# A change to a kernel

A Trainium2 kernel in Tile. Each change is traced through the code before it is run; then its result is given, and at the end why.

## The reference

~~~python
import math
import jax, jax.numpy as jnp
from jax import lax
import numpy as np
D_MODEL = 1024
BATCH = 1
SEQ = 512
DEPTH = 1
N_HEADS = 8
HEAD_DIM = 64
V_DIM = 2 * HEAD_DIM
QK_WIDTH = N_HEADS * 2 * HEAD_DIM
ATTN_WIDTH = N_HEADS * V_DIM
LRU_WIDTH = D_MODEL
LRU_BLOCKS = 8
LRU_BLOCK = LRU_WIDTH // LRU_BLOCKS
CONV_WIDTH = 4
LRU_C = 8.0
D_FF = 4 * D_MODEL
N_BUCKETS = 32
MAX_DISTANCE = 128
Q_BLOCK = 128
EPS = 1e-6
IN_WIDTH = 3 * QK_WIDTH // 2 * 0 + QK_WIDTH + QK_WIDTH + ATTN_WIDTH + 2 * LRU_WIDTH + 2 * D_MODEL
kernel_name = 'hybrid_diffattn_rglru_gated_block'
def rmsnorm(x, g):
    x32 = x.astype(jnp.float32)
    y = x32 * lax.rsqrt(jnp.mean(jnp.square(x32), axis=-1, keepdims=True) + EPS)
    return (y * g.astype(jnp.float32)).astype(x.dtype)
def rel_bucket(n):
    max_exact = N_BUCKETS // 2
    n = jnp.maximum(n, 0)
    nf = jnp.maximum(n, 1).astype(jnp.float32)
    large = max_exact + (jnp.log(nf / max_exact) / math.log(MAX_DISTANCE / max_exact)
                         * (N_BUCKETS - max_exact)).astype(jnp.int32)
    large = jnp.minimum(large, N_BUCKETS - 1)
    return jnp.where(n < max_exact, n, large)
def diff_attention(q, k, v, q_g, k_g, rel_bias, lam, subln_g, lambda_init):
    B, S = q.shape[0], q.shape[1]
    q = rmsnorm(q, q_g)
    k = rmsnorm(k, k_g)
    nb = S // Q_BLOCK
    qb = jnp.transpose(q.reshape(B, nb, Q_BLOCK, N_HEADS, 2, HEAD_DIM), (1, 0, 2, 3, 4, 5))
    k_pos = jnp.arange(S, dtype=jnp.int32)
    scale = HEAD_DIM ** -0.5
    bias_tab = rel_bias.astype(jnp.float32)
    def one_block(args):
        q_blk, blk = args
        q_pos = blk * Q_BLOCK + jnp.arange(Q_BLOCK, dtype=jnp.int32)
        rel = q_pos[:, None] - k_pos[None, :]
        bias = jnp.transpose(bias_tab[rel_bucket(rel)], (2, 0, 1))
        logits = jnp.einsum('bqhcd,bkhcd->bhcqk', q_blk, k).astype(jnp.float32) * scale
        logits = logits + bias[None, :, None]
        logits = jnp.where(rel >= 0, logits, -jnp.inf)
        p = jax.nn.softmax(logits, axis=-1)
        attn = p[:, :, 0] - lam * p[:, :, 1]
        return jnp.einsum('bhqk,bkhe->bqhe', attn.astype(v.dtype), v)
    out = lax.map(one_block, (qb, jnp.arange(nb, dtype=jnp.int32)))
    out = jnp.transpose(out, (1, 0, 2, 3, 4)).reshape(B, S, N_HEADS, V_DIM)
    out = rmsnorm(out, subln_g) * (1.0 - lambda_init)
    return out.reshape(B, S, ATTN_WIDTH)
def rg_lru_branch(xr, gr, conv_w, conv_b, w_a, b_a, w_x, b_x, lru_lambda):
    B, S, W = xr.shape
    gate = jax.nn.gelu(gr)
    xpad = jnp.pad(xr, ((0, 0), (CONV_WIDTH - 1, 0), (0, 0)))
    xc = conv_b
    for tap in range(CONV_WIDTH):
        xc = xc + xpad[:, tap:tap + S] * conv_w[tap]
    xblk = xc.reshape(B, S, LRU_BLOCKS, LRU_BLOCK)
    r = jax.nn.sigmoid(jnp.einsum('bsne,nef->bsnf', xblk, w_a) + b_a).reshape(B, S, W)
    i = jax.nn.sigmoid(jnp.einsum('bsne,nef->bsnf', xblk, w_x) + b_x).reshape(B, S, W)
    log_a = -LRU_C * r.astype(jnp.float32) * jax.nn.softplus(-lru_lambda.astype(jnp.float32))
    a = jnp.exp(log_a)
    mult = jnp.sqrt(-jnp.expm1(2.0 * log_a))
    b = mult * (i * xc).astype(jnp.float32)
    def combine(c1, c2):
        a1, b1 = c1
        a2, b2 = c2
        return a1 * a2, a2 * b1 + b2
    _, h = lax.associative_scan(combine, (a, b), axis=1)
    return (h.astype(xr.dtype)) * gate
def setup_inputs(seed: int = 0) -> dict:
    key = jax.random.key(seed)
    ks = jax.random.split(key, 24)
    f32 = jnp.float32
    nrm = lambda k, shape, scale: jax.random.normal(k, shape, f32) * scale
    gain = lambda k, shape: 1.0 + 0.05 * jax.random.normal(k, shape, f32)
    x = jax.random.normal(ks[0], (BATCH, SEQ, D_MODEL), f32)
    u = jax.random.uniform(ks[15], (DEPTH, LRU_WIDTH), f32, minval=0.9, maxval=0.999)
    a0 = u ** (1.0 / LRU_C)
    lru_lambda = jnp.log(a0) - jnp.log1p(-a0)
    return {
        'x': x,
        'norm_mix_g': gain(ks[1], (DEPTH, D_MODEL)),
        'w_in': nrm(ks[2], (DEPTH, D_MODEL, IN_WIDTH), D_MODEL ** -0.5),
        'q_norm_g': gain(ks[3], (DEPTH, HEAD_DIM)),
        'k_norm_g': gain(ks[4], (DEPTH, HEAD_DIM)),
        'lambda_q1': nrm(ks[5], (DEPTH, HEAD_DIM), 0.1),
        'lambda_k1': nrm(ks[6], (DEPTH, HEAD_DIM), 0.1),
        'lambda_q2': nrm(ks[7], (DEPTH, HEAD_DIM), 0.1),
        'lambda_k2': nrm(ks[8], (DEPTH, HEAD_DIM), 0.1),
        'subln_g': gain(ks[9], (DEPTH, V_DIM)),
        'conv_w': nrm(ks[10], (DEPTH, CONV_WIDTH, LRU_WIDTH), CONV_WIDTH ** -0.5),
        'conv_b': nrm(ks[11], (DEPTH, LRU_WIDTH), 0.02),
        'w_rg_a': nrm(ks[12], (DEPTH, LRU_BLOCKS, LRU_BLOCK, LRU_BLOCK), LRU_BLOCK ** -0.5),
        'b_rg_a': nrm(ks[13], (DEPTH, LRU_BLOCKS, LRU_BLOCK), 0.02),
        'w_rg_x': nrm(ks[14], (DEPTH, LRU_BLOCKS, LRU_BLOCK, LRU_BLOCK), LRU_BLOCK ** -0.5),
        'b_rg_x': nrm(ks[16], (DEPTH, LRU_BLOCKS, LRU_BLOCK), 0.02),
        'lru_lambda': lru_lambda,
        'w_proj_attn': nrm(ks[17], (DEPTH, ATTN_WIDTH, D_MODEL), ATTN_WIDTH ** -0.5),
        'w_proj_rnn': nrm(ks[18], (DEPTH, LRU_WIDTH, D_MODEL), LRU_WIDTH ** -0.5),
        'w_out': nrm(ks[19], (DEPTH, D_MODEL, D_MODEL), D_MODEL ** -0.5),
        'norm_mlp_g': gain(ks[20], (DEPTH, D_MODEL)),
        'w_up': nrm(ks[21], (DEPTH, D_MODEL, D_FF), D_MODEL ** -0.5),
        'w_down': nrm(ks[22], (DEPTH, D_FF, D_MODEL), D_FF ** -0.5),
        'rel_bias': nrm(ks[23], (N_BUCKETS, N_HEADS), 0.5),
    }
def reference(x, norm_mix_g, w_in, q_norm_g, k_norm_g, lambda_q1, lambda_k1, lambda_q2, lambda_k2,
              subln_g, conv_w, conv_b, w_rg_a, b_rg_a, w_rg_x, b_rg_x, lru_lambda,
              w_proj_attn, w_proj_rnn, w_out, norm_mlp_g, w_up, w_down, rel_bias):
    B, S, _ = x.shape
    offs = np.cumsum([QK_WIDTH, QK_WIDTH, ATTN_WIDTH, LRU_WIDTH, LRU_WIDTH, D_MODEL]).tolist()
    for l in range(DEPTH):
        lambda_init = 0.8 - 0.6 * math.exp(-0.3 * l)
        h = rmsnorm(x, norm_mix_g[l])
        proj = jnp.einsum('bsd,de->bse', h, w_in[l])
        q, k, v, xr, gr, g_attn, g_rnn = jnp.split(proj, offs, axis=-1)
        q = q.reshape(B, S, N_HEADS, 2, HEAD_DIM)
        k = k.reshape(B, S, N_HEADS, 2, HEAD_DIM)
        v = v.reshape(B, S, N_HEADS, V_DIM)
        lam = (jnp.exp(jnp.sum(lambda_q1[l].astype(jnp.float32) * lambda_k1[l].astype(jnp.float32)))
               - jnp.exp(jnp.sum(lambda_q2[l].astype(jnp.float32) * lambda_k2[l].astype(jnp.float32)))
               + lambda_init)
        attn_out = diff_attention(q, k, v, q_norm_g[l], k_norm_g[l], rel_bias, lam, subln_g[l], lambda_init)
        rnn_out = rg_lru_branch(xr, gr, conv_w[l], conv_b[l], w_rg_a[l], b_rg_a[l],
                                w_rg_x[l], b_rg_x[l], lru_lambda[l])
        y_attn = jnp.einsum('bse,ed->bsd', attn_out, w_proj_attn[l])
        y_rnn = jnp.einsum('bse,ed->bsd', rnn_out, w_proj_rnn[l])
        merged = jax.nn.sigmoid(g_attn) * y_attn + jax.nn.sigmoid(g_rnn) * y_rnn
        x = x + jnp.einsum('bsd,de->bse', merged, w_out[l])
        h2 = rmsnorm(x, norm_mlp_g[l])
        up = jnp.square(jax.nn.relu(jnp.einsum('bsd,df->bsf', h2, w_up[l])))
        x = x + jnp.einsum('bsf,fd->bsd', up, w_down[l])
    return x
_drawn_inputs = setup_inputs
def setup_inputs(seed=0):
    import zlib
    import numpy as np
    out = dict(_drawn_inputs(seed))
    spreads = {}
    factors = {'k_norm_g': 2.701, 'lambda_q1': 64.0, 'lambda_k2': 3.396, 'b_rg_a': 64.0, 'b_rg_x': 39.255}
    for name, (base, spread) in spreads.items():
        noise = np.random.default_rng([zlib.crc32(name.encode()), seed]).standard_normal(out[name].shape)
        drawn = base * np.exp(spread * noise) if base else spread * noise
        out[name] = __import__('jax').numpy.asarray(drawn.astype(out[name].dtype))
    for name, factor in factors.items():
        out[name] = (out[name] * factor).astype(out[name].dtype)
    return out
~~~

## The kernel

This version passes the check below. Parts that the changes do not touch are left out, as marked.

~~~python
# ... lines 1 to 4 stand in the diff
import concourse.tile as tile
from concourse import mybir
from concourse.masks import make_identity
from concourse._compat import with_exitstack
F32 = mybir.dt.float32
F32R = mybir.dt.float32r
I32 = mybir.dt.int32
AF = mybir.ActivationFunctionType
ALU = mybir.AluOpType
AX = mybir.AxisListType
ORDER = mybir.DependencyInfo(mybir.DependencyClass.NoSync, mybir.DependencyReason.DATA)
P = 128
S = 512
DM = 1024
NT = S // P
KT = DM // P
NH = 8
DFF = 4096
EPS = 1e-6
# ... lines 24 to 30 left out
def tile_block(ctx: ExitStack, tc: tile.TileContext, x, w_in, w_rga, w_rgx, w_pa, w_pr, w_o,
# ... lines 32 to 35 left out
    wp = ctx.enter_context(tc.tile_pool(name="wp", bufs=3))
    hp = ctx.enter_context(tc.tile_pool(name="hp", bufs=1))
    sm = ctx.enter_context(tc.tile_pool(name="sm", bufs=4))
# ... lines 39 to 46 left out
    class InOrder:
        def __init__(self, engine):
            self.engine = engine
        def __getattr__(self, op):
            f = getattr(self.engine, op)
            def go(*a, **k):
                ins = f(*a, **k)
                i = ins.ins if hasattr(ins, "ins") else ins
                if self.engine in last:
                    tc.add_manual_dep(i, last[self.engine], ORDER, reason="order")
                last[self.engine] = i.name
                return ins
            return go
    V, A, G, T = InOrder(nc.vector), InOrder(nc.scalar), InOrder(nc.gpsimd), nc.tensor
    def psum(tag):
        return pp.tile([P, 512], F32, tag=tag, name=tag, bufs=nb[tag])
# ... lines 63 to 66 left out
    class Weights:
# ... lines 68 to 75 left out
        def fetch(self):
            while len(self.raw) < min(len(self.reqs), len(self.units) + self.raws):
                src, a = self.reqs[len(self.raw)]
                raw = wp.tile([P, a, 1024 // a], F32, tag="wraw", name="wraw", bufs=2)
                nc.sync.dma_start(raw, src.rearrange("p (k c) -> p k c", k=a))
                self.raw.append(raw)
        def cast(self, late=None):
# ... lines 83 to 86 left out
            raw, a = self.raw[n], self.reqs[n][1]
            hi, lo = weight_pair(self.shift[n])
            A.copy(hi, raw)
            self.units.append((hi, lo))
            def rest():
                V.tensor_tensor(out=lo, in0=raw, in1=hi.bitcast(F32), op=ALU.subtract)
                self.raw[n] = None
                self.fetch()
# ... lines 95 to 101 left out
        def get(self):
            if len(self.units) == self.pos:
                self.cast()
            self.pos += 1
            return self.units[self.pos - 1]
        def free(self):
# ... lines 108 to 112 left out
    def split(hi, lo, src, scale=None):
# ... lines 114 to 119 left out
    def cols_proj(ws, acts, done, by_col=False, nu=2):
        kn = 4 * nu
        going.append(1)
        if by_col:
            us, ps = [ws.get() for _ in range(nu)], []
            for c in range(2):
                cs = slice(c * P, (c + 1) * P)
                ps.append(psum("acc"))
                for k in range(kn):
                    hi, lo = us[k // 4]
# ... lines 130 to 140 left out
        ps = [psum("acc"), psum("acc")]
        for u in range(nu):
            hi, lo = ws.get()
# ... lines 144 to 160 left out
    def fill_in(filler, amount):
        owed[0] += amount
        while owed[0] > 0:
            got = next(filler, None)
# ... lines 165 to 179 left out
        V.tensor_scalar(out=t, in0=ss, scalar1=1.0 / n, scalar2=EPS, op0=ALU.mult, op1=ALU.add)
# ... lines 181 to 184 left out
            self.b = hp.tile([P, 2 * S + 48], F32R, tag="tail", name="tail")[:, :2 * S].rearrange("p (k s) -> p k s", s=S)
# ... lines 186 to 208 left out
    OQ, OK_, OV, OX, OG, OGA, OGR = (j * DM for j in range(7))
# ... lines 210 to 233 left out
    summed = [{p: dp.tile([P, 1024], F32, name=f"up{n}{p}") for p in ("M5", "M7", "M6", "M4")} for n in range(2, 8, 2)]
    def weight_sums(behind):
        t = stg.tile([P, 1024], F32, name="sum")
# ... lines 237 to 249 left out
    def gate_out(dst, j, ps, rb=None):
        u = unit("gate", F32)
        for c in range(2):
            src = ps[c]
            if rb is not None:
                src = u[:, c, :]
# ... lines 256 to 258 left out
    with tc.tile_pool(name="p1", bufs=1) as p1:
# ... lines 260 to 262 left out
        I = InOrder(nc.tensor)
        for n in range(17):
            I.matmul(pw[:, :256], zero[:, :P], zero, start=True, stop=True)
        ssq = p1.tile([P, S], F32, name="ssq")
# ... lines 267 to 286 left out
        ps = [[psum("at"), psum("at")] for z in range(2)]
# ... lines 288 to 301 left out
        def two(k, zs=(0, 1)):
            for z in zs:
                for c in range(2):
                    w = ws[z][k // 4]
                    cs = slice(c * P, (c + 1) * P)
                    mm3(ps[z][c], (w[0][:, k % 4, cs], w[1][:, k % 4, cs]), (hu[0][:, k, :], hu[1][:, k, :]), k == 0, k == KT - 1)
# ... lines 308 to 315 left out
        late = []
# ... lines 317 to 340 left out
    V.tensor_scalar(out=qg, in0=smt[:, C_QG:C_QG + 1], scalar1=0.125, scalar2=None, op0=ALU.mult)
    kg = smt[:, C_KG:C_KG + 1]
    sg = cp.tile([P, 1], F32, name="sg")
    V.tensor_scalar(out=sg, in0=smt[:, C_SG:C_SG + 1], scalar1=1.0 - LAMBDA_INIT, scalar2=None, op0=ALU.mult)
    hb = cp.tile([P, 16], F32, name="hb")
    V.tensor_scalar(out=hb, in0=smt[:, C_BA:C_BA + 16], scalar1=0.5, scalar2=None, op0=ALU.mult)
# ... lines 347 to 352 left out
    wk = es_at.enter_context(tc.tile_pool(name="wk", bufs=1, reuse_waits="tile"))
    t2 = {n: wk.tile([P, 2], F32, name=n) for n in ("ls", "le")}
# ... lines 355 to 358 left out
    def toep_in(h):
        toep[h] = wk.tile([P, S], F32, tag="toep", name="toep", bufs=2)
        t0 = trep[h][0:1, :]
# ... lines 362 to 374 left out
    def bias_table():
# ... lines 376 to 386 left out
        for (c0, n), o in zip(parts, ohs):
            ps = psum("at")
# ... lines 389 to 402 left out
        V.tensor_tensor(out=pv, in0=lv[:, :, 0, :], in1=lv[:, :, 1, :], op=ALU.mult)
        ls, le = t2["ls"], t2["le"]
        V.tensor_reduce(out=ls, in_=pv, axis=AX.X, op=ALU.add)
        A.activation(le, ls, AF.Exp)
        V.scalar_tensor_tensor(out=lneg, in0=le[:, 1:2], scalar=-LAMBDA_INIT, in1=le[:, 0:1], op0=ALU.add, op1=ALU.subtract)
    def softplus():
        lam = smt[:, C_LM:C_LM + KT]
        ab, e, den, s, s2, po, tmp, mx = t8
        V.tensor_scalar(out=mx, in0=lam, scalar1=-1.0, scalar2=0.0, op0=ALU.mult, op1=ALU.max)
        V.memset(po, 1.0 / 17.0)
        A.activation(ab, lam, AF.Abs)
        A.activation(e, ab, AF.Exp, scale=-1.0)
        yield
        V.tensor_scalar(out=den, in0=e, scalar1=2.0, scalar2=None, op0=ALU.add)
# ... lines 417 to 419 left out
        V.tensor_tensor(out=s, in0=e, in1=tmp, op=ALU.mult)
        yield
        V.tensor_tensor(out=s2, in0=s, in1=s, op=ALU.mult)
# ... lines 423 to 428 left out
        V.tensor_tensor(out=tmp, in0=po, in1=s, op=ALU.mult)
        yield
        V.scalar_tensor_tensor(out=den, in0=tmp, scalar=2.0, in1=mx, op0=ALU.mult, op1=ALU.add)
        yield
        V.tensor_scalar(out=sp[:, 0, :], in0=den, scalar1=-4.0, scalar2=None, op0=ALU.mult)
        V.tensor_scalar(out=sp[:, 1, :], in0=den, scalar1=2.0, scalar2=None, op0=ALU.mult)
        yield
    def qkv_pair(j, qk, v):
# ... lines 437 to 455 left out
        def turn(qi, qn, gsc, hh):
            ps = psum("at")
# ... lines 458 to 479 left out
        banks = {o: [] for o in (OQ, OK_, OV)}
        qn = {o: [] for o in (OQ, OK_)}
        pend, half = [], []
        for o, qi, gsc in ((OK_, 1, kg), (OQ, 0, qg), (OV, None, None)):
            for t, cost in enumerate(proj(o, banks[o])):
                half.append(None)
                ready = half.pop(0) if len(half) > 2 else None
# ... lines 487 to 506 left out
    def attention(fills, qks, vs, pads):
# ... lines 508 to 537 left out
        def soft_b(s):
# ... lines 539 to 543 left out
            r2 = sm.tile([P, 1], F32, tag="r2", name="r2")
# ... lines 545 to 547 left out
        def turn(s):
# ... lines 549 to 555 left out
            hi, lo = (pt[z][:, :i + 1, qs] for z in range(2))
            A.copy(hi, tv)
            st["low", s] = lo, tv, hi
        def turn_low(s):
            lo, tv, hi = st["low", s]
# ... lines 561 to 580 left out
        def post_b(h):
            of, sq = st["of", h]
            ps = psum("at")
# ... lines 584 to 604 left out
        def at(step, f, *a):
# ... lines 606 to 642 left out
    def rnn_chunk(j, rp):
# ... lines 644 to 653 left out
        def conv(px):
# ... lines 655 to 667 left out
            def tail():
# ... lines 669 to 688 left out
        def gates(cs):
            for c in cs:
                t = 2 * j + c
                th = []
                for z in range(2):
                    ps = psum("at")
# ... lines 695 to 746 left out
    def y_rnn(mh):
        act = lambda k: (R[k][:, 0, :], R[k][:, 1, :])
        firsts = []
        for j in range(4):
# ... lines 751 to 762 left out
            if j == 1:
                ps = [[psum("acc"), psum("acc")] for _ in firsts]
                for u in range(2):
                    for b, f in zip(ps, firsts):
                        hi, lo = wb.get()
# ... lines 768 to 838 left out
    fin = ctx.enter_context(tc.tile_pool(name="fin", bufs=1, reuse_waits="tile"))
    h2 = fin.tile([P, 16 * 1024 + 64], F32R, name="h2")
    onesr = h2[:, :1]
    h2 = h2[:, 48:48 + 16 * 1024].rearrange("p (r i f s) -> p r i f s", r=2, i=4, f=8)
    x2 = fin.tile([P, KT, S], F32, name="x2")
    for k in range(0, KT, 2):
        nc.sync.dma_start(x2[:, k:k + 2, :], x[:, k * S:(k + 2) * S].rearrange("p (k s) -> p k s", s=S))
    r2 = fin.tile([P, S], F32, name="r2")
    scratch = fin.tile([P, 4, S], F32, tag="us1", name="scratch")
    V.tensor_copy(onesr, ones)
    ssq = scratch[:, 1, :]
    owing, late = [], []
# ... lines 851 to 853 left out
        V.tensor_tensor(out=dst[:, 1], in0=src, in1=dst[:, 0].bitcast(F32), op=ALU.subtract)
# ... lines 855 to 857 left out
    def merged(j):
        def done(ps):
            q = [fin.tile([P, 2, 256], F32, tag=f"q{j % 2 * 2 + c}", name="q") for c in range(2)]
            d = h2[:, :, j]
            for c in range(2):
                t = 2 * j + c
                V.tensor_tensor(out=x2[:, t, :], in0=ps[c], in1=x2[:, t, :], op=ALU.add)
                A.activation(q[c], x2[:, t, :].rearrange("p (u s) -> p u s", u=2), AF.Copy, scale=smt[:, C_G2 + t:C_G2 + t + 1])
# ... lines 866 to 868 left out
            def sums():
                fs = fin.tile([P, 4, 256], F32, tag="fs", name="fs")
                sums_to(fs, *(q[m // 2][:, m % 2] for m in (1, 0, 3, 2)))
                if j == 3:
                    late.append(lambda: hi_part(d[:, :, 4:8], fs))
                else:
                    hi_part(d[:, :, 4:8], fs)
                late.append(lambda: lo_part(d[:, :, 4:8], fs))
            def squares():
                for c in range(2):
                    t = 2 * j + c
                    sq = ssq if t == 0 else scratch[:, 2 + t % 2, :]
                    A.activation(sq, x2[:, t, :], AF.Square)
                    if t:
                        late.append(lambda sq=sq: V.tensor_tensor(out=ssq, in0=ssq, in1=sq, op=ALU.add))
            owing.extend((squares, sums) if j == 3 else (sums, squares))
        return cols_proj(wb, lambda k: mT[k], done)
    FORM = {"M1": 0, "M4": 1, "M2": 2, "M5": 3, "M6": 4, "M7": 5, "M3": 6}
    ACT8 = {"M1": 0, "M4": 3, "M2": 2, "M5": 4, "M6": 5, "M7": 6, "M3": 7}
    BANK = {"M2": "X", "M5": "Z", "M3": "Z"}
    ORDER7 = ("M1", "M5", "M6", "M2", "M7", "M3", "M4")
    every = (0, 1, 2, 3)
    steps = []
    def products(kind, a, order=ORDER7):
        steps.extend((kind, a, p, every) for p in order)
    for d in range(4):
        if d:
            products("up", 2 * d)
# ... lines 897 to 904 stand in the diff
    number = {o: n for n, o in enumerate(ops)}
    class Task:
        def __init__(self, engine, us, go, after, land):
# ... lines 908 to 915 stand in the diff
        return t
    def join(t, *after):
        for x in after:
# ... lines 919 to 925 stand in the diff
    places = ["wp"] * 4 + ["fin"]
    def load_task(what, src):
        def go(tag):
            t = (wp if tag == "wraw" else fin).tile([P, 4, 256], F32, tag=tag, name="raw", bufs=len(buffers[tag]))
            nc.sync.dma_start(t, src.rearrange("p (k c) -> p k c", k=4))
            raw[what] = t
        t = task("SP", 0.1, go, (), LOAD)
        t.raw = what
        users[what] = [t]
        return t
    def cast_task(o, what, after):
        n = number[o]
        def go():
            place = places[n % len(places)]
# ... lines 940 to 953 stand in the diff
    def weight_tasks(kind, a):
        def unit(p, what, *after):
            o = kind, a, p
            casts[o] = cast_task(o, what, after)
            lows[o] = low_task(o, what, (casts[o],))
# ... lines 959 to 965 stand in the diff
            users[y].append(t)
            return t
        if kind == "pl":
            for p in ("b0", "b2", "b1", "b3"):
                unit(p, (kind, a, p), load_task((kind, a, p), w_up[a, int(p[1])]))
        elif kind == "up":
            for p in ORDER7:
                b = {"M1": 0, "M2": 2, "M3": 3}.get(p)
                unit(p, (kind, a, p), load_task((kind, a, p), summed[a // 2 - 1][p] if b is None else w_up[a, b]))
        else:
            b = w_dn[2 * a[0] + a[1]].rearrange("a b p c -> (a b) p c") if kind == "dn" else w_up[a]
            w = [(kind, a, f"b{q}") for q in range(4)]
            l = [load_task(w[q], b[q]) for q in range(4)]
            m1 = unit("M1", w[0], l[0])
            s5 = grow("DVE", w[0], w[1], m1, l[1])
            m5 = unit("M5", w[0], s5)
            s7 = grow("POOL", w[1], w[3], s5, l[3])
            s6 = grow("DVE", w[0], w[3], m5, l[3])
            m6 = unit("M6", w[0], s6)
            s4 = grow("POOL", w[0], w[2], m6, l[2])
            unit("M2", w[2], l[2])
# ... lines 987 to 989 left out
    for kind, a in dict.fromkeys(s[:2] for s in steps):
        weight_tasks(kind, a)
    two = lambda b: b.rearrange("p (u s) -> p u s", u=2)
    one = lambda t: t.rearrange("p (m u) s -> p m u s", m=1)
    made = {}
    def begin(n):
        if forms[n] is None:
            if n % 2:
                t = fin.tile([P, 7168 + 64], F32R, tag="us1", name="us")[:, 48:48 + 7168]
            else:
                t = hp.tile([P, 7168], F32R, tag="hT", name="us")
            forms[n] = t.rearrange("p (r f h s) -> p r f h s", r=2, f=7, h=2)
    def q_tag(n, i):
        return f"q{(0, 2, 1, 3)[i] if n % 2 else i}"
    def quarter(n, i):
        if (n, i) not in quads:
            quads[n, i] = fin.tile([P, 2, 256], F32, tag=q_tag(n, i), name="q")
        return quads[n, i]
    def rest(n, m):
        if (n, "r", m) not in quads:
            quads[n, "r", m] = (fin if m else hp).tile([P, 2, 2, 256], F32, tag="fs" if m else "tail", name="fs")
        return quads[n, "r", m]
    def hi_go(n, f0, f1, src):
        def go():
            begin(n)
            hi_part(forms[n][:, :, f0:f1], src())
        return go
    def lo_go(n, f0, f1, src):
        return lambda: lo_part(forms[n][:, :, f0:f1], src())
    def squared(q, src):
        A.activation(q, src, AF.Relu)
        A.activation(q, q, AF.Square)
    held = {}
    def first_use(tag, t):
        join(t, *held.get(tag, ()))
# ... lines 1025 to 1032 stand in the diff
            made[n, f] = h, l
        if n >= 2:
            join(h, last_of_chunk[n // 2 - 1])
        if n == 1:
            join(h, norm_split)
        return h, l
    def total_task(n, m, *after):
        def go():
            q = [quarter(n, i) for i in range(4)]
            fs = [rest(n, k) for k in range(m // 2 + 1)]
# ... lines 1043 to 1049 stand in the diff
        held.setdefault(tag, []).append(t)
        if m == 3:
            held["tail"].append(t)
        for i in ((0, 2), (1,), (1, 0), (3,))[m]:
            held[q_tag(n, i)].append(t)
        return t
    def totals(n, q0, q1, q2, q3):
        t0 = total_task(n, 0, q0, q2)
# ... lines 1058 to 1075 stand in the diff
            return [t]
        i, f = {"M2": (1, 0), "M7": (2, 1), "M3": (3, 2)}[p]
        def go():
            q = quarter(n, i)
            if p == "M7":
# ... lines 1081 to 1088 stand in the diff
        return [t]
    def plain_posts(n, c, u, pe, state):
        out = []
# ... lines 1092 to 1098 stand in the diff
            if u == 1:
                join(t, state[i])
            state[i] = t
            out.append(t)
            if u == 1 and i:
                form_tasks(n, (0, 0, 1, 2)[i], (0, 1, 2, 3)[i], lambda i=i: one(quarter(n, i)), (t,), q_tag(n, i))
        if c == u == 1:
            totals(n, *(state[i] for i in range(4)))
        return out
    DOWN = {"M1": (0, 0, 1), "M2": (0, 0, 1), "M6": (1, 0, -1), "M5": (1, 1, 1), "M7": (1, 1, -1), "M3": (1, 0, 1), "M4": (0, 1, 1)}
    scale_tasks = {}
    def down_posts(a, p, pe, us):
        ch, m = a
        c, h, sign = DOWN[p]
        t0, s = 4 * m + 2 * c, slice(256 * h, 256 * h + 256)
        def place():
            return x2[:, t0 + us.start:t0 + us.stop, s]
        def go():
            ps = banks["dn", a, BANK.get(p, "Y")]
            b = ps[us.start][:, :256].rearrange("p (o s) -> p o s", o=1) if isinstance(ps, tuple) else two(ps)[:, us]
            o = place()
            if sign < 0:
                V.tensor_tensor(out=o, in0=o, in1=b, op=ALU.subtract)
# ... lines 1122 to 1128 stand in the diff
            def scaled():
# ... lines 1130 to 1136 stand in the diff
        return [t]
    done_at = {}
    s2 = hp.tile([P, 2, S], F32R, tag="tail", name="s2")
    I = InOrder(nc.tensor)
    ready = [lambda: casts[ops[0]].go()]
    for n in range(3):
        ready.append(lambda n=n: (lows[ops[n]].go(), casts[ops[n + 1]].go()))
    first = [t for t in plan if t.raw][:4]
    n_ready = [0]
    def load():
        while first and (len(first) > 2 or len(wb.raw) == len(wb.reqs)):
            t = first.pop(0)
            t.start = -20.0
            tag = ("ra", "rb", "wraw", "wraw")[3 - len(first)]
            buffers[tag].append(t.raw)
            del buffers[tag][0]
            t.go(tag)
    def ahead():
        load()
        if slots[0] > 0 and ops[n_ready[0]] in raw:
            slots[0] -= 1
            ready[n_ready[0]]()
            n_ready[0] += 1
    for j in range(4):
        if j == 2:
            wb.raws = 2
        for n, _ in enumerate(merged(j)):
            load()
            while late and n == 1:
                late.pop(0)()
            if j == 3 and n == 0:
                ahead()
                ahead()
            while owing and n == 0:
                owing.pop(0)()
    ahead()
    ahead()
    for n in range(n_ready[0]):
        casts[ops[n]].start = -20.0
        if n < n_ready[0] - 1:
            lows[ops[n]].start = -20.0
# ... lines 1178 to 1189 stand in the diff
    state = {}
    def bank_task(key, us, go, after, fresh):
        if fresh:
            seq.append(key)
            if len(seq) > 8:
                after = list(after) + queue[seq[-9]]
        else:
            after = list(after) + queue.get(key, [])
        return task("PE", us, go, after)
    def norm_go():
        ps = banks["norm"] = psum("acc")
        for z in range(2):
            I.matmul(ps, onesr.broadcast_to([P, P]), s2[:, z], start=z == 0, stop=z == 1)
    def product_go(o, pairs, u, fresh):
        kind, a, p = o
        b, f = (kind, a, BANK.get(p, "Y")), FORM[p]
        split_y = kind == "dn" and a[0] == 3 and b[2] == "Y"
        def go():
            if b not in banks:
                banks[b] = (psum("acc"), psum("acc")) if split_y else psum("acc")
            hi, lo = units[o]
            if kind == "dn" and a[1] == 0 and p == "M1" and u.start == 0:
                I.matmul((banks[b][0] if split_y else banks[b])[:, :64], hi[:, 0, :P], forms[2 * a[0]][:, 0, f, 0, :64], start=True, stop=True)
            for v in range(u.start, u.stop):
                d = banks[b][v][:, :256] if split_y else banks[b][:, 256 * v:256 * v + 256]
                for z, i in enumerate(pairs):
                    for e, (l, r) in enumerate(((hi, 0), (hi, 1), (lo, 0))):
                        act = h2[:, r, i, ACT8[p]] if kind != "dn" else forms[2 * a[0] + i // 2][:, r, f, i % 2]
                        I.matmul(d, l[:, i, P * v:P * v + P], act, start=fresh and z == e == 0 and (v == 0 or split_y),
                                 stop=i == 3 and e == 2, skip_group_check=True)
        return go
    def plain_go(o, half):
        kind, a, p = o
        oc, kc = int(p[1]) % 2, int(p[1]) // 2
        def go():
            hi, lo = units[o]
            if kc == half == 0:
                for u in range(2):
                    banks[kind, a, oc, u] = psum("acc")
            for m in range(4 * half, 4 * half + 4):
                u, i = (m // 4, m % 4) if kc else (m % 2, m // 2)
                for e, (l, r) in enumerate(((hi, 0), (hi, 1), (lo, 0))):
                    I.matmul(banks[kind, a, oc, u], l[:, i, P * u:P * u + P], h2[:, r, i, 2 * kc:2 * kc + 2], start=kc == i == e == 0, stop=kc == 1 and i == 3 and e == 2)
        return go
    for kind, a, p, pairs in steps:
        o = kind, a, p
        if kind == "pl":
# ... lines 1237 to 1253 stand in the diff
            continue
        if (kind, a) not in state:
            state[kind, a] = {}
        b = kind, a, BANK.get(p, "Y")
        split_y = kind == "dn" and a[0] == 3 and b[2] == "Y"
        fresh = b not in queue
        after = [lows[o]]
        if kind == "dn":
            after += [x for i in pairs for x in made[2 * a[0] + i // 2, FORM[p]]]
        elif a == 1 and p in ("M5", "M6", "M7", "M3"):
            after.append(low3)
        end = 3 in pairs
        posts = []
# ... lines 1267 to 1272 stand in the diff
                posts += now
            else:
                queue[key] = []
        queue[b] = posts
        if end:
            free_at[o] = pe
        if kind == "dn" and a[1] == 1:
            last_of_chunk[a[0]] = pe
# ... lines 1281 to 1341 stand in the diff
    n = np.maximum(d, 0)
    nf = np.maximum(n, 1).astype(np.float32)
    large = 16 + (np.log(nf / np.float32(16)) / np.float32(math.log(8.0)) * np.float32(16)).astype(np.int32)
    b = np.where(n < 16, n, np.minimum(large, NBUCKET - 1))
    oh = np.zeros((64, TW), np.float32)
    for y in range(TW):
        oh[b[y] if d[y] >= 0 else NBUCKET, y] = 1.0
    return oh
def kernel(**inputs):
    import concourse.bacc as _bacc
    from concourse.bass_utils import run_bass_kernel_spmd as _run
    g = {k: np.asarray(v) for k, v in inputs.items()}
    pt = lambda a: a.reshape(-1, KT, P).transpose(2, 0, 1).reshape(P, -1)
    smalls = np.concatenate([
        pt(g["conv_w"][0]), pt(g["conv_b"]), pt(g["b_rg_a"].reshape(1, DM)), pt(g["b_rg_x"].reshape(1, DM)), pt(g["lru_lambda"]),
# ... lines 1357 to 1366 left out
    for name, a in ins.items():
        a = np.ascontiguousarray(a)
        arrays[f"in_{name}_dram"] = a
        args.append(nc.dram_tensor(f"in_{name}_dram", a.shape, mybir.dt.from_np(a.dtype), kind="ExternalInput").ap())
    args.append(nc.dram_tensor("out_0_dram", (DM, S), F32, kind="ExternalOutput").ap())
# ... lines 1372 to 1375 left out
~~~

## The check

Each version is built for the chip and then run in the instruction-level simulator with its race detector on. The run must end, and the outputs must be finite and agree with the reference within bounds. A version can fail by a data race, a semaphore race, a deadlock, NaN or inf, wrong values, a read of memory that it has not written, or a refusal by the build. The simulator fills memory that was never written with NaN and refuses most reads of bytes that still belong to an earlier tile. Tile gives a tile its slot at its first write; tiles of one tag take their slots in the order in which the code first writes them, while other ready work may be reordered; a deadlock over slots is found when the kernel is built. The race detector takes semaphore waits and drains, with what follows from them, as order. Queue order serves between TensorE's matmuls and transposes, except in the row-tile case below; on another engine it does not order a compute instruction's write after an earlier compute instruction's read, whatever the distance. It also counts as data races, when nothing orders them, two engines on one PSUM bank and 32-partition quadrant, reads included; two matmuls from different row tiles of one tiling mode into one bank and quadrant; and two Pool instructions in which different Q7 cores both read or both write the same 16 partitions, the cores being counted from each operand's start partition. A wait on an engine's compute instruction covers its earlier compute instructions. Most reads of SBUF or PSUM bytes last written under another tensor's name are refused, padding included.

## Change 1, to the kernel above

~~~diff
--- before.py
+++ after.py
@@ -1,4 +1,6 @@
+import heapq
 import math
+import random
 from contextlib import ExitStack
 import numpy as np
 import concourse.bass as bass
@@ -897,8 +899,8 @@
         else:
             products("pl", 0, ("b0", "b2", "b1", "b3"))
         products("uq", 2 * d + 1)
-        products("dn", (d, 0), ("M1", "M2"))
-        steps.extend(("dn", (d, 0), p, q) for p, q in (("M5", (0, 1)), ("M6", every), ("M5", (2, 3))))
+        products("dn", (d, 0), ("M1",))
+        steps.extend(("dn", (d, 0), p, q) for q, ps in (((0, 1), ("M2", "M5", "M6")), ((2, 3), ("M6", "M2", "M5"))) for p in ps)
         products("dn", (d, 0), ("M7", "M3", "M4"))
         products("dn", (d, 1))
     ops = list(dict.fromkeys(s[:3] for s in steps))
@@ -908,8 +910,8 @@
             self.engine, self.us, self.go, self.after, self.land = engine, us, go, list(after), us + land
             self.then, self.start, self.due, self.raw, self.frees = [], None, None, None, []
     plan = []
-    def task(engine, us, go, after=(), land=0.0):
-        t = Task(engine, us, go, [x for x in after if x is not None], land)
+    def task(engine, us, go, after=(), land=None):
+        t = Task(engine, us, go, [x for x in after if x is not None], AFTER.get(engine, 0.0) if land is None else land)
         for x in t.after:
             x.then.append(t)
         plan.append(t)
@@ -919,7 +921,10 @@
             if x is not None and x not in t.after:
                 t.after.append(x)
                 x.then.append(t)
-    LOAD, SUM = 4.4, 4.9
+    LOAD, SUM, HOP, TRIES = 4.4, 4.9, 0.06, 400
+    AFTER = {"PE": 0.17, "DVE": 0.09, "ACT": 0.09}
+    dve = lambda columns: 0.08 + 0.00105 * columns
+    act = lambda columns: 0.1 + 0.00085 * columns
     raw, units, quads, forms, banks = {}, {}, {}, [None] * 8, {}
     users = {}
     buffers = {"ra": [None], "rb": [None], "wraw": [None, None]}
@@ -940,14 +945,14 @@
             own = place == "fin"
             units[o] = weight_pair((0 if own else 64) if o[0] != "pl" else 192 if own else 0, fin if own else None)
             A.copy(units[o][0], raw[what])
-        t = task("ACT", 1.05, go, after)
+        t = task("ACT", act(1024), go, after)
         users[what].append(t)
         return t
     def low_task(o, what, after):
         def go():
             hi, lo = units[o]
             V.tensor_tensor(out=lo, in0=raw[what], in1=hi.bitcast(F32), op=ALU.subtract)
-        t = task("DVE", 1.16, go, after)
+        t = task("DVE", dve(1024), go, after)
         users[what].append(t)
         return t
     casts, lows = {}, {}
@@ -959,7 +964,7 @@
             return lows[o]
         def grow(engine, x, y, *after):
             if engine == "DVE":
-                t = task("DVE", 1.16, lambda: V.tensor_tensor(out=raw[x], in0=raw[x], in1=raw[y], op=ALU.add), after)
+                t = task("DVE", dve(1024), lambda: V.tensor_tensor(out=raw[x], in0=raw[x], in1=raw[y], op=ALU.add), after)
             else:
                 t = task("POOL", 0.9, lambda: G.dma_start(raw[x], raw[y], accum_op=ALU.add), after, SUM)
             users[x].append(t)
@@ -1025,8 +1030,8 @@
         held[tag] = []
     def form_tasks(n, f0, f1, src, after, *tags):
         w = f1 - f0
-        h = task("ACT", 0.22 + 0.42 * w, hi_go(n, f0, f1, src), after)
-        l = task("DVE", 0.1 + 0.53 * w, lo_go(n, f0, f1, src), (h,))
+        h = task("ACT", act(512 * w), hi_go(n, f0, f1, src), after)
+        l = task("DVE", dve(512 * w), lo_go(n, f0, f1, src), (h,))
         for tag in tags:
             held.setdefault(tag, []).extend((h, l))
         for f in range(f0, f1):
@@ -1043,7 +1048,7 @@
             x, y, op = ((0, 2, ALU.subtract), (None, 1, ALU.subtract), (1, 0, ALU.subtract), (3, None, ALU.add))[m]
             f = fs[0][:, 0 if m == 1 else 1]
             V.tensor_tensor(out=fs[m // 2][:, m % 2], in0=f if x is None else q[x], in1=f if y is None else q[y], op=op)
-        t = task("DVE", 0.63, go, after)
+        t = task("DVE", dve(512), go, after)
         tag = "fs" if m >= 2 else "tail"
         if m % 2 == 0:
             first_use(tag, t)
@@ -1058,18 +1063,22 @@
         t1 = total_task(n, 1, t0, q1)
         t2 = total_task(n, 2, q0, q1)
         t3 = total_task(n, 3, t1, q3)
-        form_tasks(n, 3, 5, lambda: rest(n, 0), (t0, t1), "tail")
+        if n % 2:
+            for f in (4, 3):
+                form_tasks(n, f, f + 1, lambda f=f: rest(n, 0)[:, f - 3:f - 2], (t1 if f == 4 else t0,), "tail")
+        else:
+            form_tasks(n, 3, 5, lambda: rest(n, 0), (t0, t1), "tail")
         form_tasks(n, 5, 7, lambda: rest(n, 1), (t2, t3), "fs")
     def up_posts(n, a, p, pe, state):
         bank = lambda: banks["uq" if n % 2 else "up", a, BANK.get(p, "Y")]
         if p in ("M1", "M5", "M6"):
             i = {"M1": 1, "M5": 2, "M6": 3}[p]
-            t = task("ACT", 0.62, lambda: A.copy(quarter(n, i), two(bank())), (pe,))
+            t = task("ACT", act(512), lambda: A.copy(quarter(n, i), two(bank())), (pe,))
             first_use(q_tag(n, i), t)
             state[i] = t
             return [t]
         if p == "M4":
-            t = task("ACT", 1.26, lambda: squared(quarter(n, 0), two(bank())), (pe,))
+            t = task("ACT", 0.1 + 2 * act(512), lambda: squared(quarter(n, 0), two(bank())), (pe,))
             first_use(q_tag(n, 0), t)
             held[q_tag(n, 0)].append(t)
             totals(n, t, state[1], state[2], state[3])
@@ -1081,8 +1090,8 @@
                 V.tensor_tensor(out=q, in0=q, in1=two(bank()), op=ALU.subtract)
             else:
                 V.tensor_tensor(out=q, in0=two(bank()), in1=q, op=ALU.add if p == "M2" else ALU.subtract)
-        t = task("DVE", 0.66, go, (pe, state[i]))
-        s = task("ACT", 1.26, lambda: squared(quarter(n, i), quarter(n, i)), (t,))
+        t = task("DVE", dve(512), go, (pe, state[i]))
+        s = task("ACT", 0.1 + 2 * act(512), lambda: squared(quarter(n, i), quarter(n, i)), (t,))
         held[q_tag(n, i)].append(s)
         state[i] = s
         form_tasks(n, f, f + 1, lambda: one(quarter(n, i)), (s,), q_tag(n, i))
@@ -1092,7 +1101,7 @@
         for i, b in zip(((1, 0), (3, 2))[c], range(2)):
             def go(i=i, b=b):
                 squared(quarter(n, i)[:, u], banks["pl", n, c, u][:, 256 * b:256 * b + 256])
-            t = task("ACT", 0.85, go, (pe,))
+            t = task("ACT", 0.1 + 2 * act(256), go, (pe,))
             if u == 0:
                 first_use(q_tag(n, i), t)
             held[q_tag(n, i)].append(t)
@@ -1122,7 +1131,7 @@
             else:
                 V.tensor_tensor(out=o, in0=b, in1=o, op=ALU.add)
         w = us.stop - us.start
-        t = task("DVE", 0.66 if w == 2 else 0.41, go, [pe] + [scale_tasks[x] for x in range(t0 + us.start, t0 + us.stop)] * (ch == 0))
+        t = task("DVE", dve(256 * w), go, [pe] + [scale_tasks[x] for x in range(t0 + us.start, t0 + us.stop)] * (ch == 0))
         for x in range(us.start, us.stop):
             done_at.setdefault((t0 + x, h), []).append(t)
         if ch == 3 and p in ("M2", "M7", "M3", "M4"):
@@ -1130,7 +1139,7 @@
                 o = place()
                 V.tensor_tensor(out=o, in0=o, in1=r2[:, s].rearrange("p (o s) -> p o s", o=1).broadcast_to([P, w, 256]), op=ALU.mult)
                 nc.sync.dma_start(out[(t0 + us.start) * P:(t0 + us.stop) * P, s].rearrange("(u p) s -> p u s", p=P), o)
-            k = task("DVE", 0.66 if w == 2 else 0.41, scaled, (turned,))
+            k = task("DVE", dve(256 * w), scaled, (turned,))
             for x in range(us.start, us.stop):
                 join(k, *done_at[t0 + x, h])
             k.land += 3.0
@@ -1178,12 +1187,12 @@
     owing.pop(0)()
     while late:
         late.pop(0)()
-    sum3 = task("DVE", 1.7, owing.pop(0))
-    high3 = task("ACT", 1.05, lambda: late.pop(0)(), (sum3,))
-    low3 = task("DVE", 1.16, lambda: late.pop(0)(), (high3,))
+    sum3 = task("DVE", 4 * dve(256), owing.pop(0))
+    high3 = task("ACT", act(1024), lambda: late.pop(0)(), (sum3,))
+    low3 = task("DVE", dve(1024), lambda: late.pop(0)(), (high3,))
     held["q2"], held["q3"], held["fs"] = [sum3], [sum3], [sum3, high3, low3]
-    norm_high = task("ACT", 0.62, lambda: A.copy(s2[:, 0], ssq))
-    norm_split = task("DVE", 0.63, lambda: V.tensor_tensor(out=s2[:, 1], in0=ssq, in1=s2[:, 0].bitcast(F32), op=ALU.subtract), (norm_high,))
+    norm_high = task("ACT", act(512), lambda: A.copy(s2[:, 0], ssq))
+    norm_split = task("DVE", dve(512), lambda: V.tensor_tensor(out=s2[:, 1], in0=ssq, in1=s2[:, 0].bitcast(F32), op=ALU.subtract), (norm_high,))
     turned = None
     last_of_chunk, pe, queue, seq = {}, None, {}, []
     free_at = {}
@@ -1237,17 +1246,19 @@
             oc, kc = int(p[1]) % 2, int(p[1]) // 2
             for half in range(2):
                 pe = task("PE", 2.73, plain_go(o, half), (pe, lows[o]))
+                pe.label = o
                 if kc == half == 0:
                     seq.extend((kind, a, oc, u) for u in range(2))
                 if kc:
                     queue[kind, a, oc, half] = plain_posts(a, oc, half, pe, state)
             if p == "b3":
                 pe = task("PE", 0.46, norm_go, (pe, norm_split))
+                pe.label = "norm"
                 seq.append("norm")
-                turn = task("DVE", 0.66, lambda: V.tensor_scalar(out=r2, in0=banks["norm"], scalar1=1.0 / DM, scalar2=EPS, op0=ALU.mult, op1=ALU.add), (pe,))
+                turn = task("DVE", dve(512), lambda: V.tensor_scalar(out=r2, in0=banks["norm"], scalar1=1.0 / DM, scalar2=EPS, op0=ALU.mult, op1=ALU.add), (pe,))
                 queue["norm"] = [turn]
                 for t in range(KT):
-                    scale_tasks[t] = task("DVE", 0.63, lambda t=t: V.tensor_tensor(out=x2[:, t, :], in0=x2[:, t, :], in1=r2, op=ALU.mult), (turn,))
+                    scale_tasks[t] = task("DVE", dve(512), lambda t=t: V.tensor_tensor(out=x2[:, t, :], in0=x2[:, t, :], in1=r2, op=ALU.mult), (turn,))
                 turned = task("DVE", 3.35, lambda: V.reciprocal(r2, r2), scale_tasks.values())
                 held["tail"] = [pe]
             free_at[o] = pe
@@ -1267,6 +1278,7 @@
         for u in (slice(0, 1), slice(1, 2)) if split_y else (slice(0, 2),):
             key = (*b, u.start) if split_y else b
             pe = bank_task(key, 2.73 * len(pairs) / 4 * (u.stop - u.start) / 2, product_go(o, pairs, u, fresh), [pe, *after], fresh)
+            pe.label = (o, pairs, u.start)
             if split_y or end:
                 now = down_posts(a, p, pe, u) if kind == "dn" else up_posts(a, a, p, pe, state[kind, a])
                 queue[key] = now
@@ -1281,61 +1293,102 @@
     for n, o in enumerate(ops):
         if n >= len(places):
             join(casts[o], free_at[ops[n - len(places)]])
-    HOP = 0.15
-    left = {t: len(t.then) for t in plan}
     clk = 0.0
     for t in plan:
         if t.engine == "PE":
-            t.due = clk
+            t.ideal = clk
             clk += t.us
-    todo = [t for t in plan if not t.then]
-    while todo:
-        t = todo.pop()
-        late_start = min([x.due - t.land - (HOP if x.engine != t.engine else 0.0) for x in t.then], default=2e3)
-        t.due = late_start if t.due is None else min(t.due, late_start)
-        for x in t.after:
-            left[x] -= 1
-            if not left[x]:
-                todo.append(x)
-    assert all(t.due is not None for t in plan)
-    free = {"PE": 0.0, "DVE": 3.0, "ACT": 3.0, "POOL": 0.0, "SP": 0.0}
     began = [t for t in plan if t.start is not None]
-    wait = [t for t in plan if t.start is None]
-    end_of = lambda t: t.start + t.land
-    busy_raw = lambda what: what is not None and any(x.start is None or end_of(x) > now for x in users[what])
-    now = 0.0
-    while wait:
-        for e in free:
-            if free[e] > now + 1e-9:
-                continue
-            best = None
-            for t in wait:
-                if t.engine != e or best is not None and best.due <= t.due:
+    begun = {t: t.start for t in began}
+    first_held = {g: list(h) for g, h in buffers.items()}
+    def hop(x, t):
+        return HOP if x.engine != t.engine else x.us - x.land if x.engine == "PE" else 0.0
+    def set_due():
+        left = {t: len(t.then) for t in plan}
+        for t in plan:
+            t.due = t.ideal if t.engine == "PE" else 2e3
+        todo = [t for t in plan if not t.then]
+        while todo:
+            t = todo.pop()
+            for x in t.after:
+                x.due = min(x.due, t.due - x.land - hop(x, t))
+                left[x] -= 1
+                if not left[x]:
+                    todo.append(x)
+    def lay_out(rank):
+        for t in plan:
+            t.start = begun.get(t)
+        held_by = {g: list(h) for g, h in first_held.items()}
+        free = {"PE": 0.0, "DVE": 3.0, "ACT": 3.0, "POOL": 0.0, "SP": 0.0}
+        left = {t: sum(x.start is None for x in t.after) for t in plan}
+        coming, ready = [], {e: [] for e in free}
+        tags = {}
+        open_users = {w: sum(x.start is None for x in u) for w, u in users.items()}
+        raw_free = {}
+        def comes(t):
+            heapq.heappush(coming, (max([x.start + x.land + hop(x, t) for x in t.after], default=0.0), t.id))
+        for t in plan:
+            if t.start is None and not left[t]:
+                comes(t)
+        now = 0.0
+        todo = len(plan) - len(began)
+        while todo:
+            while coming and coming[0][0] <= now + 1e-9:
+                t = plan[heapq.heappop(coming)[1]]
+                heapq.heappush(ready[t.engine], (rank[t.id], t.id))
+            for e in free:
+                if free[e] > now + 1e-9 or not ready[e]:
                     continue
-                if any(x.start is None or end_of(x) + (HOP if x.engine != e else 0.0) > now + 1e-9 for x in t.after):
-                    continue
-                if t.raw and all(busy_raw(h[0]) for h in buffers.values()):
-                    continue
-                best = t
-            if best is not None:
-                best.start = now
-                free[e] = now + best.us
-                wait.remove(best)
-                if best.raw:
-                    tag = min((g for g, h in buffers.items() if not busy_raw(h[0])), key=lambda g: max((end_of(x) for x in users.get(buffers[g][0], ())), default=-30.0))
-                    buffers[tag].append(best.raw)
-                    del buffers[tag][0]
-                    best.go = lambda go=best.go, tag=tag: go(tag)
-        times = [v for v in free.values() if v > now + 1e-9]
-        times += [x for t in plan if t.start is not None for x in (end_of(t), end_of(t) + HOP) if x > now + 1e-9]
-        if wait:
-            now = min(times)
+                t = plan[ready[e][0][1]]
+                if t.raw:
+                    can = [g for g, h in held_by.items() if h[0] is None or not open_users[h[0]] and raw_free.get(h[0], -1.0) <= now + 1e-9]
+                    if not can:
+                        continue
+                    tags[t] = min(can, key=lambda g: raw_free.get(held_by[g][0], -1.0))
+                    held_by[tags[t]] = held_by[tags[t]][1:] + [t.raw]
+                heapq.heappop(ready[e])
+                t.start = now
+                free[e] = now + t.us
+                todo -= 1
+                for w in t.uses:
+                    open_users[w] -= 1
+                    raw_free[w] = max(raw_free.get(w, -1.0), t.start + t.land)
+                for x in t.then:
+                    left[x] -= 1
+                    if not left[x]:
+                        comes(x)
+            times = [v for e, v in free.items() if v > now + 1e-9]
+            times += [coming[0][0]] if coming else []
+            times += [v for v in raw_free.values() if v > now + 1e-9] if ready["SP"] else []
+            now = min([v for v in times if v > now + 1e-9], default=1e4)
+            if now > 1e3:
+                return now, None
+        return max(t.start + t.us for t in plan if t.engine == "PE"), tags
+    for n, t in enumerate(plan):
+        t.id = n
+        t.uses = [w for w, u in users.items() if t in u]
+    set_due()
+    rank = [t.due for t in plan]
+    best, tags = lay_out(rank)
+    rng = random.Random(1)
+    import time; t0=time.time(); print("first", best)
+    for n in range(TRIES):
+        at = rng.uniform(-20.0, best)
+        other = [r + (rng.gauss(0.0, 2.0) if t.engine != "PE" and at < t.due < at + 30.0 else 0.0) for r, t in zip(rank, plan)]
+        got = lay_out(other)[0]
+        if got <= best:
+            best, rank = got, other
+    print("time", time.time()-t0)
+    best, tags = lay_out(rank)
+    print("model PE end", best, "ideal", clk, {e: sum(t.us for t in plan if t.engine == e) for e in ("DVE", "ACT", "POOL")})
     pes = [t for t in plan if t.engine == "PE"]
-    print("model PE end", pes[-1].start + pes[-1].us, "ideal", sum(t.us for t in pes), {e: sum(t.us for t in plan if t.engine == e) for e in free})
     for x, t in zip(pes, pes[1:]):
-        if t.start - x.start - x.us > 0.2: print("stall at", round(t.start, 1), round(t.start - x.start - x.us, 2), pes.index(t), [(y.engine, round(end_of(y), 2)) for y in t.after if end_of(y) > t.start - 0.3])
-    for t in sorted((t for t in plan if t not in began), key=lambda t: t.start):
-        t.go()
+        if t.start - x.start - x.us > 0.2: print("stall at", t.label, round(t.start, 1), round(t.start - x.start - x.us, 2), pes.index(t), [(y.engine, round(y.start + y.land, 2)) for y in t.after if y.start + y.land > t.start - 0.3])
+    for t in sorted((t for t in plan if t not in begun), key=lambda t: t.start):
+        if t in tags:
+            t.go(tags[t])
+        else:
+            t.go()
     es_ps.close()
 def _onehot():
     d = 511 - np.arange(TW)
~~~

### Trace

**Step 1. The diff, hunk by hunk.**
- Imports: `heapq` and `random` are added.
- Steps: the `dn (d, 0)` order becomes M1 whole, then M2, M5, M6 on pairs (0,1), then M6, M2, M5 on pairs (2,3), then M7, M3, M4. PSUM banks X, Y, Z are touched.
- `task` takes a default `land` per engine; `HOP`, `AFTER`, `dve` and `act` are cost figures.
- Cast, low, grow, total and post tasks: only durations change.
- `totals`: for odd n the form task for 3..5 is split into f=4 (after t1) and f=3 (after t0), on tags `tail` and `us1`.
- Labels on PE tasks, for printing.
- The list scheduler is rewritten, with 400 random trials; load tags come from `tags`. Emission is still sorted by `t.start`.

**Step 2. Steps and weight units.** Does the order of `ops` change? `dict.fromkeys` keeps first appearances: M1, M2, M5, M6, M7, M3, M4 for (d,0). That was the order before, so `number[o]` and `places[n % 5]` are the same. What moves is `free_at`, set under `if end`, with `end = 3 in pairs`. M6 now frees first, then M2, then M5. With M1 = k, the cast of k+8 waits for M6 and the cast of k+6 for M2. Could the slots lock? Everything they need (M6, M2, M5 on pairs 2,3) stands on PE before M7, and none of those products needs a cast of k+6 or later. `weight_pair` is left out, so its slot count cannot be formed; no cycle is visible.

**Step 3. Forms needed by each half.** `after += [x for i in pairs for x in made[2 * a[0] + i // 2, FORM[p]]]`: pairs (0,1) need form 2d, pairs (2,3) need 2d+1. For M6, `FORM` is 4; for M5 it is 3. Does the split in `totals` still fill `made`? `form_tasks(n, f, f + 1, ...)` fills `made[n, 4]` and `made[n, 3]`. The source `rest(n, 0)[:, f-3:f-2]` is `[P,1,2,256]`, the same shape that `one(quarter)` gives elsewhere. Slice 1 is written by t1 (`fs[0][:, 1]`), slice 0 by t0, and each form waits for its own writer. `lambda f=f` binds. Both pairs of tasks go into `held["tail"]`, and both `h` join `last_of_chunk` or `norm_split`. This place holds.

**Step 4. Banks X and Z, d=0.** M2 (0,1): bank X is not in `queue`, so it is fresh, `start` is set at v=0, z=0, e=0 only, and `end` is False, so `queue[key] = []` with no post. M5 (0,1) does the same on Z. M2 (2,3) then finds X in `queue`, so it is not fresh and accumulates; `end` is True and one post is made. The PSUM page of the Trainium skill says a matmul with the first flag clears the written-bits of the whole bank over the quadrants it writes; X, Y and Z are separate tiles, so one open group does not clear another.

**Step 5. Bank Y, d=0.** `BANK.get("M6", "Y")` is Y. M1 is whole and its post is in `queue[Y]`. M6 (0,1) is not fresh, waits for M1's post, and adds on top of M1. `split_y` is False because `a[0]` is 0, and `end` is False, so no post follows. M6 (2,3) completes the sum and makes one post with sign −1, from `"M6": (1, 0, -1)`. The trips d=1 and d=2 go the same way.

**Step 6. Bank Y, d=3.** Is M6's first half still without a post here? `split_y = kind == "dn" and a[0] == 3 and b[2] == "Y"` is now True for M6 of (3,0). The loop runs over `(slice(0, 1), slice(1, 2))`. The gate is

`if split_y or end:` followed by `now = down_posts(a, p, pe, u) if kind == "dn" else ...`

With pairs (0,1), `end` is False, yet `split_y` alone opens the gate. So two `down_posts` are created for M6 (0,1), at u=0 and u=1, and two more for M6 (2,3).

By hand for u=0: m=0, `c, h, sign = 1, 0, -1`, t0 = 4·0 + 2·1 = 2, s = 0..256. `place()` is `x2[:, 2:3, 0:256]`. First post: `V.tensor_tensor(out=o, in0=o, in1=b, op=ALU.subtract)` subtracts M1 plus pairs 0 and 1 of M6. Then M6 (2,3) waits for that post through `queue[key]` and adds pairs 2 and 3, with `fresh` False. Second post: the same `x2` slice loses M1 plus all of M6. The u=1 trip does the same to `x2[:, 3:4, 0:256]`.

Did this gate serve before? Before, M6 had `every`, so in chunk 3 each Y product was whole and `split_y or end` never met a half; only M5 was halved, and it sits in Z. The new half of M6 is the first partial product in a split bank. The slice is therefore reduced by an extra M1 plus half of M6.

**Step 7. Does anything undo it?** M3 and M7 write (1,0) and (1,1); each posts its own bank sum once. `scaled` multiplies by r2 and stores, for M3 at (1,0), after joining `done_at`, which includes both M6 posts. Nothing adds the excess back. M1 is a 512-deep Strassen-type product, of ordinary size beside the output, so rows 2·128 to 4·128, columns 0 to 256 are finite and plainly off.

**Step 8. Is the early read itself an offence met first?** The post is after the PE task in `after`, and the second half waits for the post, so bank and quadrant are not touched by two engines at once. The PSUM page says hardware allows a synchronised read of a partial sum in mid-group, and the matmuls pass `skip_group_check=True`. So the read gives a value, not a refusal.

**Step 9. The scheduler.** Does emission keep dependences? A task comes when `left` is 0, at `x.start + x.land + hop`; for PE after PE, `hop` is `x.us - x.land`, giving `x.start + x.us`. Starts therefore strictly follow predecessors, so sorting by `t.start` is a legal order. Loads take a tag only when `open_users` of the held raw is 0. One weak spot: if no layout were feasible, `tags` would be None and `t in tags` would raise; feasibility cannot be settled from the page. `t.label` is set on all three kinds of PE task, and `t.ideal` on every PE task.

**Step 10. New names.** `act` in `product_go` and `y_rnn` is local. The outer loops rebind `n`, `t`, `x` and `at`, but the printed task closures bind their own. `import time` and the prints do nothing on the chip.

**Step 11. Weighing.** The double subtraction in chunk 3 is certain on every schedule, since it sits in the list of tasks and not in their order. Slot trouble from the changed freeing order is only possible. The forecast is that the build and run finish, and that the output disagrees in the M6 quadrant, output rows 256 to 511, columns 0 to 255.

Verdict before the run: it gives wrong values (chance of passing: 4 in 100).

### Result

The version gave wrong values.

~~~text
output 0 (1, 512, 1024): relative error 1.876e-01 (under 2e-2 is asked for); farthest at (0, 120, 432): -2.10471773147583 for 2.2252416610717773
~~~

## Trying a fix

Step 6 found it: the farthest element (0, 120, 432) is token 120, output row 432, inside slice x2[:, 3:4, 0:256] that M6 of (3, 0) posts twice. A repair must post only once `end` holds, keeping the halves; the gate alone decides that.

~~~diff
--- before.py
+++ after.py
@@ -1280,5 +1280,5 @@
             pe = bank_task(key, 2.73 * len(pairs) / 4 * (u.stop - u.start) / 2, product_go(o, pairs, u, fresh), [pe, *after], fresh)
             pe.label = (o, pairs, u.start)
-            if split_y or end:
+            if end:
                 now = down_posts(a, p, pe, u) if kind == "dn" else up_posts(a, a, p, pe, state[kind, a])
                 queue[key] = now
~~~

M6 (0, 1) in chunk 3 now leaves its two Y banks open with an empty queue entry, still after M1's posts; M6 (2, 3) adds to them and posts once per bank. Every other Y product there has all pairs, so its posts stay. Two fewer vector tasks shift the random draws and so the emission order, which could expose a slot deadlock or a tight dependence; the dependences of the two halves of M6 remain complete, so this risk is likely small. Chance of passing: 90 in 100.

The patched version passed the check.

The pass confirms that posting on `end` alone removes the wrong values, and no deadlock or race showed; the patched version was not run on a chip. The patch cures the fault and adds no order. It gives up only the two extra read-outs of unfinished banks, none of the halves. The printed code shows no second place to mend. The cost figures and the new list scheduler were never tested apart.

## Why change 1 failed

The rule comes from the code: a post adds or subtracts its whole bank in `x2`, so each finished product may be posted only once, after its last pairs. The same gate stood in the first kernel, harmless because M6 ran with `every` and only M5, in bank Z, was halved. The error is arithmetic in the program, so a chip would compute it too (not run).

The trace in hindsight. The forecast before the first run was right, and steps 6 and 7 decided it: their tile numbers, column range, sign and excess hold when recounted.

Step 2 rested on the left-out `weight_pair`; no slot trouble stopped either run. Step 9's doubt about a layout without `tags` is settled for both versions, since each was built and gave an output. Had no layout been found, the unset `start` of a task would have raised an error in the sort at the latest, before `t in tags` was reached. Step 8's reading, that a synchronised read of an open bank gives a value, fits a failing run that ended with numbers. The patched version's pass also bears out step 5: the two halves of M6 add up in bank Y with one post at the end.

To carry over. When a schedule change splits an accumulated product into partial steps, check each condition that triggers its read-out, special cases such as the last chunk included, so that a running PSUM sum is applied to each destination only as often as the algorithm asks.
